# A change to a kernel

A Trainium2 kernel in raw Bass. Each change is traced through the code before it is run; then its result is given, and at the end why.

## The inputs

From the reference program:

~~~python
D_MODEL = 1024
BATCH = 1
SEQ = 256
DEPTH = 2
GRID_W = 64
CTX_LEN = 256
HEAD_DIM = 64
MLA_HEADS = D_MODEL // (2 * HEAD_DIM)
MLA_Q_RANK = 3 * D_MODEL // 8
MLA_KV_RANK = D_MODEL // 4
MLA_NOPE = HEAD_DIM
MLA_ROPE = HEAD_DIM // 2
MLA_QK = MLA_NOPE + MLA_ROPE
MLA_V = HEAD_DIM
NA_HEADS = D_MODEL // (2 * HEAD_DIM)
NA_WIN_ROWS = 8
NA_WIN_COLS = 16
D_IN = MLA_Q_RANK + MLA_KV_RANK + MLA_ROPE + 3 * NA_HEADS * HEAD_DIM
ROPE_THETA = 10000.0
Q_BLOCK = 128
CONV_WIDTH = 31
PEER_HEADS = 8
PEER_N_KEYS = 128
PEER_N_EXPERTS = PEER_N_KEYS * PEER_N_KEYS
PEER_TOPK = 16
PEER_KEY_DIM = 256
PEER_TOKEN_BLOCK = 128
EPS = 1e-6
CHUNK = 64
RMS_EPS = 1e-6
D_FF = 2816
DA_HEADS = 4
DA_HEAD_DIM = 64
DA_V_DIM = 2 * DA_HEAD_DIM
DA_WIDTH = DA_HEADS * DA_V_DIM
ML_HEADS = 4
ML_QK_DIM = 64
ML_V_DIM = 128
ML_WIDTH = ML_HEADS * ML_V_DIM
ML_CONV = 4
ML_QK_COLS = 2 * ML_HEADS * ML_QK_DIM
MIX_WIDTH = DA_WIDTH + ML_WIDTH
SPLIT_IDX = tuple(int(s) for s in np.cumsum(COLS)[:-1])
def setup_inputs(seed=0):
    out = dict(first_inputs(seed))
    for name, value in second_inputs(seed + 1).items():
        if name != "x":
            out[name + "_2"] = value
    return out
def setup_inputs(seed=0):
    import zlib
    import numpy as np
    out = dict(_drawn_inputs(seed))
    spreads = {}
    factors = {'g_norm1': 2.741,
     'mla_g_qa': 8.0,
     'mla_g_kva': 4.627,
     'mla_g_q': 8.0,
     'mla_g_k': 8.0,
     'na_g_q': 8.0,
     'na_g_k': 8.0,
     'na_rpb': 6.724,
     'conv_b_pw1': 18.234,
     'conv_b_ln': 8.297,
     'ml_conv_b_2': 7.95,
     'g_norm2': 3.027,
     'conv_b_dw': 8.0,
     'conv_g_ln': 2.979,
     'conv_b_pw2': 3.104}
    for name, (base, spread) in spreads.items():
        noise = np.random.default_rng([zlib.crc32(name.encode()), seed]).standard_normal(out[name].shape)
        drawn = base * np.exp(spread * noise) if base else spread * noise
        out[name] = jnp.asarray(drawn.astype(out[name].dtype))
    for name, factor in factors.items():
        out[name] = (out[name] * factor).astype(out[name].dtype)
    return out
~~~

## The kernel

This version passes the check below. Parts that the changes do not touch are left out, as marked.

~~~python
import itertools
import math
from collections import namedtuple
from contextlib import ExitStack
import numpy as np
import concourse.bass as bass
from concourse import mybir
F32 = mybir.dt.float32
F32R = mybir.dt.float32r
U32 = mybir.dt.uint32
ALU = mybir.AluOpType
ACT = mybir.ActivationFunctionType
AX_X = mybir.AxisListType.X
P = 128
D = 1024
KC = D // P
# ... lines 17 to 19 left out
GRID_W = 64
H = 8
# ... lines 22 to 25 left out
NKEY = 128
TOPK = 16
# ... lines 28 to 33 left out
LAYERS = 2
# ... lines 35 to 40 left out
HALF = D // 2
# ... lines 42 to 48 left out
PICKS = H * TB * TOPK
SPAN, LAST = 1, 4
TURNED = PICKS - LAST
GROUPS = TURNED // SPAN
PER_CHOICE = TOPK // SPAN
PER_HEAD = TB * PER_CHOICE
WEIGHED = GROUPS + LAST
CHOICES = TB * H
LEAD = 3
CHOOSE_AT = {3: 1, 9: 2, **{PER_CHOICE * i: i + TB for i in range(1, CHOICES - TB)}}
QUERY_AT = {2: 1, 6: 2, **{PER_HEAD * (h - LEAD) + PER_CHOICE: h for h in range(LEAD, H)}}
LATE_BANKS = [2, 3]
# ... lines 61 to 67 stand in the diff
COL_GROUPS = 4
COL_WIDTH = P // COL_GROUPS
COLS_FIRST = 144
ALL_BANKS = [4, 5, 6, 7, 0, 1, 2, 3]
AHEAD = 4
SOFTMAX_AHEAD = AHEAD - 1
SEAM_PRODUCTS = 6
def columns():
    at, out = 0, {}
    sizes = [("c", 8), ("c_ctx", 8), ("b_ada", LAYERS * 48), ("g_norm1", LAYERS * 8), ("g_norm2", LAYERS * 8),
             ("g_qa", 3), ("g_kva", 2), ("g_q", 1), ("g_k", 1), ("na_g_q", 1), ("na_g_k", 1),
             ("b_pw1", 16), ("w_dw", 8 * TAPS), ("b_dw", 8), ("g_ln", 8), ("b_ln", 8), ("b_pw2", 8),
             ("gains", LAYERS * 48), ("subln", LAYERS), ("ml_w", LAYERS * 4 * ML_TAPS), ("ml_b", LAYERS * 4),
             ("ml_g", LAYERS), ("b_i", LAYERS), ("b_f", LAYERS), ("lam", LAYERS * 256)]
# ... lines 82 to 86 left out
def constants():
    at, out = 0, {}
    for name, n in [("ident", P), ("ones", P), ("zeros", P), ("pair", P), ("iota", P), ("rot_da", P),
# ... lines 90 to 95 left out
for _l in range(LAYERS):
# ... lines 97 to 161 left out
def attention_order(items, pair):
    order = [("S", i) for i in range(AHEAD)]
    for i in range(items + 1):
        if i < items:
            order.append(("T", i))
        if i >= pair and i % pair == 0:
            order.append(("O", i // pair - 1))
# ... lines 169 to 171 left out
def softmax_order(items, pair):
    order = [("S", i) for i in range(SOFTMAX_AHEAD)]
    for i in range(items + 1):
        if i < items:
            order.append(("T", i))
        if i >= pair and i % pair == 0:
            order.append(("O", i // pair - 1))
# ... lines 179 to 181 left out
def make_plan():
# ... lines 183 to 187 left out
        before, plan.bank_set = plan.bank_set, banks
# ... lines 189 to 271 left out
    for c in range(KC):
        pair = plan.tiles(2)
        a["t_pw1"] += pair
        a["pw1"].append(plan.product(pair[1]))
# ... lines 276 to 291 left out
    for l in range(LAYERS):
# ... lines 293 to 309 left out
def bass_two_blocks(nc, stream, mod_rows_in, c_rows, x_cols, ctx_cols, cols_in, const_in, tab_attn, tab_mix, rpb_windows, keys_in, gain_rows,
                    experts, out):
# ... lines 312 to 314 left out
    with ExitStack() as ctx:
# ... lines 316 to 319 left out
        weights = sb("weights", [P, SLOTS, D])
# ... lines 321 to 323 left out
        w_hi = sb("w_hi", [P, 2, D], F32R)
        w_lo = sb("w_lo", [P, 2, D], F32R)
        a_hi = sb("a_hi", [P, KC, T], F32R)
        a_lo = sb("a_lo", [P, KC, T], F32R)
# ... lines 328 to 331 left out
        mod = sb("mod", [P, LAYERS, 48, 2])
        gain = sb("gain", [P, 5, KC])
        cond = sb("cond", [P, KC, COL_WIDTH])
        mod_rows = sb("mod_rows", [P, 4, HALF])
# ... lines 336 to 354 left out
        def carve(sizes):
# ... lines 356 to 359 left out
            assert at <= T * NKEY, at
            return got
        A = carve([("a2", KC * S2), ("ctx", KC * T), ("cq", 3 * T), ("ckv", 2 * S2), ("kr", S2),
                   ("qn", 4 * T), ("kn", 4 * S2), ("vn", 4 * S2), ("qm", H * T), ("km", H * S2), ("vm", 4 * S2),
                   ("tab", 2 * T + TB * T), ("nb", TB * H * T), ("oT", KC * T), ("pt", 2 * 4 * T), ("spare", D)])
# ... lines 365 to 382 left out
        shifted = A["a2"][:, AHEAD * S2:2 * AHEAD * S2].rearrange("p (b k) -> p b k", b=AHEAD)
        rope_tmp = A["ctx"][:, 0:S2]
        kv_rstd = A["ctx"][:, S2:2 * S2]
        p_turn = [A[name][:, 4 * T * e:4 * T * (e + 1)].rearrange("p (k t) -> p k t", k=4)
                  for name in ("ctx", "pt") for e in range(2)]
        R = carve([("keys", 2 * H * NKEY), ("hb", TB * D), ("q", LEAD * 2 * T), ("s", LEAD * TB * 2 * NKEY),
# ... lines 389 to 395 stand in the diff
        score = R["s"].rearrange("p (r b e k) -> p r b e k", r=LEAD, b=TB, e=2)
        score2 = R["s2"].rearrange("p (b e k) -> p b e k", b=TB, e=2)
        top_v = R["tv"].rearrange("p (b e k) -> p b e k", b=TB, e=2)
        top_i = R["ti"].bitcast(U32).rearrange("p (b e k) -> p b e k", b=TB, e=2)
        top_f = R["tf"].rearrange("p (b e k) -> p b e k", b=TB, e=2)
        cand = R["cand"].rearrange("p (b k) -> p b k", b=TB)
        cand2 = R["cand2"].rearrange("p (b k) -> p b k", b=TB)
        best = R["bv"].rearrange("p (b k) -> p b k", b=TB)
        best_p = R["bp"].bitcast(U32).rearrange("p (b k) -> p b k", b=TB)
        ab_u = R["ab"][:, 0:64].bitcast(U32).rearrange("p (e n) -> p e n", e=2)
        ab_f = R["ab"][:, 64:128].rearrange("p (e b k) -> p e b k", e=2, b=TB)
        eq = R["eq"].rearrange("p (b k a) -> p b k a", b=TB, k=TOPK)
        pick = R["res"].rearrange("p (e b k) -> p e b k", e=2, b=TB)
# ... lines 409 to 416 stand in the diff
        PAD = T + TAPS - 1
        V = carve([("diags", EARLY_TAPS * P), ("pad", KC * PAD), ("acc", KC * T), ("sg", 4 * T), ("tmp", 2 * T), ("rows", 3 * D)])
        padded = V["pad"].rearrange("p (c t) -> p c t", c=KC)
        tap_diags = [R[name][:, P * k:P * (k + 1)] for name, n in (("keys", EARLY_TAPS), ("uv", TAP_ROWS * KC)) for k in range(n)]
        assert len(tap_diags) >= TAPS * len(TAPPED)
        acc = V["acc"].rearrange("p (c t) -> p c t", c=KC)
# ... lines 423 to 439 left out
        gains_post = arena[:, T * NKEY - len(BLOCKS) * D:].rearrange("p (s n) -> p s n", n=D)
# ... lines 441 to 451 left out
        halves = lambda a: [a[:, 0:D], a[:, D:2 * D]]
        c_row = mod_flat[:, 0:D]
        row_ring = halves(A["oT"]) + halves(A["pt"]) + [A["spare"], mod_flat[:, D:2 * D], A["ctx"][:, D:2 * D]]
        late_rows = [V["rows"][:, D * k:D * (k + 1)] for k in range(3)] + \
            [R["uv"][:, D * (TAP_ROWS + k):D * (TAP_ROWS + k + 1)] for k in range(LATE_ROWS - 3)]
        mod_at = [(l, m) for l, first, end in ADA_PARTS[1:] for m in range(4 * first, 4 * end)]
        W_BASE, F_BASE = {}, {}
        for f in range(2 * LAYERS):
# ... lines 460 to 462 left out
        for f in range(2 * LAYERS):
# ... lines 464 to 469 left out
        hi_ready = sem("hi_ready")
# ... lines 471 to 508 left out
        nb_ready = sem("nb_ready")
        max_ready = sem("max_ready")
        exp_ready = sem("exp_ready")
        probs_ready = sem("probs_ready")
        logits_ready = sem("logits_ready")
        gate_exp = sem("gate_exp")
# ... lines 515 to 520 stand in the diff
        weighed = sem("weighed")
        diag_ready = sem("diag_ready")
        v_used = sem("v_used")
        y_copied = sem("y_copied")
        act_ready = sem("act_ready")
        w_ready = sem("w_ready")
# ... lines 527 to 581 left out
        def landed(l, pick_no):
            before = l * len(range(pick_no % PAIR_RING, PICKS, PAIR_RING))
            return 16 * (before + pick_no // PAIR_RING + 1)
# ... lines 585 to 587 left out
        squared = {"peer0": sq[:, :], "late0": sq[:, :], "conv": R["uv"][:, (TAP_ROWS - 2) * D:TAP_ROWS * D],
# ... lines 589 to 650 left out
        def _(pool):
# ... lines 652 to 658 left out
            def rest_of_rows():
                pool.wait_ge(v_used, PICKS)
                for k in range(LATE_ROWS):
                    pool.dma_start(late_rows[k], mod_rows_in[EARLY_ROWS + k]).then_inc(late_landed, 16)
            def attn():
# ... lines 664 to 672 left out
                for b in range(TB):
# ... lines 674 to 677 left out
                    pool.tensor_tensor(nb[:, b], nb[:, b], mask.to_broadcast([P, T // GRID_W, H, GRID_W]), ALU.add).then_inc(nb_ready, 1)
                weight_rows(BIAS_AT[-1], EARLY_ROWS)
            def peer(l):
                base = PICKS * l
                for k in range(PICKS):
                    if k % TOPK == 0:
                        pool.wait_ge(expert_ready, CHOICES * l + k // TOPK + 1)
                    if base + k >= PAIR_RING:
                        pool.wait_ge(v_used, base + k - PAIR_RING + 1)
# ... lines 687 to 694 stand in the diff
                if name == "attn":
                    attn()
                elif name == "peer":
                    peer(k)
                elif name == "conv":
                    rest_of_rows()
        @block.scalar
        def _(act):
# ... lines 703 to 744 left out
            def root(pr, key):
                inverse_root(pr, rstd[:, NORMS[key] % 2, norm_cols.get(key, slice(0, T))], D)
# ... lines 747 to 750 left out
            def split_high_half(pl, i, o, half):
                t, _ = stream_tile(pl, i, o)
                part = slice(HALF * half, HALF * (half + 1))
                act.activation(w_hi[:, o % 2, part], weights[:, t.unit, part], ACT.Copy).then_inc(hi_ready, 1)
# ... lines 755 to 760 left out
            def row_root_of(n, b, row, scale, eps):
                act.activation(x_tok[:, b, :], row, ACT.Square,
# ... lines 763 to 769 left out
            def pre_row(s, b):
# ... lines 771 to 774 left out
                row_root_of(2 * s, b, old_rows(s, b), 1.0 / D, "eps")
            def scale_last(s):
                act.wait_ge(rows_rooted, TB * (2 * s + 1))
                act.activation(scaled_rows(s)[:, 1, HALF:D], old_rows(s, 1)[:, HALF:D], ACT.Copy,
                               scale=row_root[:, 2, 1:2]).then_inc(scaled_second, 1)
            def post_rows(s, done, count, halved):
                scale, eps = (4.0 / D, "eps4") if halved else (1.0 / D, "eps")
# ... lines 782 to 785 left out
            def mix_high_half(l, o, half):
                t = PL["mix", l]["t", MIX_SPLIT[o][0], MIX_SPLIT[o][1]]
                part = slice(HALF * half, HALF * (half + 1))
                act.activation(w_hi[:, o % 2, part], weights[:, t.unit, part], ACT.Copy).then_inc(mix_hi, 1)
# ... lines 790 to 805 left out
            def split_high_input(key, pl, gain_col):
                for c in range(KC):
# ... lines 808 to 813 left out
                    act.activation(a_hi[:, c, :], bank(pr)[:, T * i:T * (i + 1)], ACT.Copy,
# ... lines 815 to 912 left out
            def peer(l):
                pl = PL["peer", l]
                key = f"peer{l}"
                base = PICKS * l
# ... lines 917 to 920 left out
                act.dma_start(R["keys"], keys_in[l]).then_inc(keys_loaded, 16)
# ... lines 922 to 931 left out
                def first_head(b, products, pr):
# ... lines 933 to 935 left out
                    for half, row in enumerate(pl["rows"][2 * b:2 * b + 2]):
                        copy_product(row, h_rows[:, b, HALF * half:HALF * (half + 1)], bank(row))
# ... lines 938 to 944 left out
                def diagonals(n):
                    act.wait_ge(weighed, WEIGHED * l + n + 1)
                    for k in range(SPAN * n, SPAN * (n + 1)):
                        if base + k >= DIAGS:
                            act.wait_ge(v_used, base + k - DIAGS + 1)
                        act.activation(diag[:, k % DIAGS, :], const("ident"), ACT.Copy,
                                       scale=act_w[:, k:k + 1]).then_inc(diag_ready, 1)
# ... lines 952 to 970 left out
                for k in range(TURNED, PICKS):
                    gelu(k, k + 1)
                act.preload_act_table_set(ROOT_SET)
                act.wait_ge(v_used, base + PICKS - TOPK)
                for half in range(2):
                    act.activation(y_rows[:, half, :], ps[:, half, :], ACT.Copy).then_inc(y_copied, 1)
            def conv_phase():
# ... lines 978 to 1002 left out
                inverse_root(pl["var"], rstd[:, 0, :], D)
                act.preload_act_table(ACT.Silu)
                for c in range(KC):
                    act.wait_ge(centred, 3 + c)
                    act.activation(a_in[:, c, :], acc[:, c, :], ACT.Silu, bias=col("b_ln", c)).then_inc(conv_act, 1)
                act.preload_act_table_set(ROOT_SET)
            def ffn(f):
                pl = PL["ffn", f]
# ... lines 1011 to 1016 stand in the diff
                start_split(pl, 1)
                split_high_half(pl, 0, 1, 0)
                pre_row(s, 0)
                split_high_half(pl, 0, 1, 1)
                pre_row(s, 1)
                act.preload_act_table(ACT.Silu)
                split_high_input(("ffn", f), pl, lambda c: col("gains", 48 * l + 32 * j + c))
                if s == 0:
                    act.wait_ge(y_copied, 2 * TB * LAYERS)
# ... lines 1026 to 1190 left out
        def _(pe):
# ... lines 1192 to 1224 left out
            def ada_block(part, q, i=0):
# ... lines 1226 to 1228 left out
                for m, t in enumerate(tiles[4 * q:4 * q + 4]):
                    loaded(t, i)
                    for j in range(2):
                        k = 2 * m + j
                        rows = slice(COL_WIDTH * (k % COL_GROUPS), COL_WIDTH * (k % COL_GROUPS + 1))
                        ins = pe.matmul(bank(pr)[rows, :], cond[:, k, :], weights[:, t.unit, HALF * j:HALF * (j + 1)],
# ... lines 1235 to 1263 left out
            def attn():
                pl = PL["attn"]
                def head_sums(j):
                    rows, src, width = heads[j][0:3]
                    pe.wait_ge(head_sq, j + 1)
                    for c, pr in enumerate(pl["hn"][j]):
                        ones = const("ones", slice(0, rows), 0, rows) if width == QK else const("pair")
# ... lines 1271 to 1397 left out
            def turn_rows(s, products, chunks, second):
                for pr in products:
                    claim(pr)
                if s:
                    for _ in range(SEAM_PRODUCTS):
                        pe.matmul(bank(products[3]), const("ident"), con[:, 0:HALF], start=True, stop=True)
# ... lines 1404 to 1418 left out
            def first_matrix(pl, i, o, count, dst, chunks=None):
                t, turn = stream_tile(pl, i, o)
                for k in range(KC):
# ... lines 1422 to 1426 left out
                    pe.matmul(dst, w_hi[:, o % 2, cut], a_hi[:, k, :], start=(k == 0), stop=False)
                    pe.matmul(dst, w_hi[:, o % 2, cut], a_lo[:, k, :], start=False, stop=False)
                    ins = pe.matmul(dst, w_lo[:, o % 2, cut], a_hi[:, k, :], start=False, stop=(k == KC - 1))
# ... lines 1430 to 1432 left out
            def y_rows_of(tb, half, o, b, start):
                at = slice(P * tb, P * (tb + 1))
                cut = slice(HALF * half, HALF * (half + 1))
                for n, (v, w) in enumerate(((v_hi, w_hi), (v_lo, w_hi), (v_hi, w_lo))):
# ... lines 1437 to 1454 left out
            def peer(l):
                pl = PL["peer", l]
                base = PICKS * l
# ... lines 1458 to 1470 left out
                    finish(ins, pr)
                def values(n):
                    b = n % PER_HEAD // PER_CHOICE
                    for k in range(SPAN * n, SPAN * (n + 1)):
                        pe.wait_ge(diag_ready, TURNED * l + k + 1)
# ... lines 1476 to 1482 stand in the diff
                def first_head(b, tiles, products, pr, key):
                    for e, (t, q) in enumerate(zip(tiles, products)):
                        claim(q)
                        linear(t, bank(q)[:, 0:P], lambda k: a_in[:, k, block_cols[b]],
                               chunks=FEEDS[key] if e == 0 else None).then_inc(tile_done[t.unit], 1)
# ... lines 1488 to 1495 left out
                    for half, row in enumerate(pl["rows"][2 * b:2 * b + 2]):
                        turn(row, [(bank(row)[:, P * c:P * (c + 1)], a_in[:, 4 * half + c, block_cols[b]], P)
# ... lines 1498 to 1520 left out
                if l == LAYERS - 1:
# ... lines 1522 to 1596 left out
            def mix(l):
# ... lines 1598 to 1605 left out
                def split_columns(what, c):
# ... lines 1607 to 1609 left out
                    for k in range(KC):
# ... lines 1611 to 1615 left out
                        pe.matmul(dst, w_hi[:, o % 2, cut], a_hi[:, k, :], start=(k == 0), stop=False)
                        pe.matmul(dst, w_hi[:, o % 2, cut], a_lo[:, k, :], start=False, stop=False)
                        ins = pe.matmul(dst, w_lo[:, o % 2, cut], a_hi[:, k, :], start=False, stop=(k == KC - 1))
# ... lines 1619 to 1636 left out
                def values_of(what, y0):
                    def part(m):
                        o = MIX_SPLIT.index((what, m))
                        for j in range(2):
                            k = 2 * m + j
                            cut = slice(HALF * j, HALF * (j + 1))
                            split_landed(o, j)
                            for b in range(TB):
                                at = slice(P * b, P * (b + 1))
                                for n, (a, w) in enumerate(((a_hi, w_hi), (a_lo, w_hi), (a_hi, w_lo))):
# ... lines 1647 to 1703 left out
                def output(k):
# ... lines 1705 to 1707 left out
                    for b in range(TB):
                        for half in range(2):
                            ins = pe.matmul(ps[:, 2 * b + half, :], y_t[:, k, P * b:P * (b + 1)],
                                            weights[:, t.unit, HALF * half:HALF * (half + 1)],
# ... lines 1712 to 1725 left out
        def _(dve):
            order = {"n": 0, "i": None, "per": 0}
            def link(ins):
                ins.then_inc(dve_order, 1)
                order["n"] += 1
                n = order["n"]
                dve.wait_ge(dve_order, n if order["i"] is None else order["i"] * order["per"] + n)
            def looped(i, per):
                order.update(i=i, per=per, n0=order["n"])
            def unlooped(times):
                assert order["n"] - order["n0"] == order["per"], order
# ... lines 1737 to 1740 left out
            def gains(part):
                l = ADA_PARTS[part][0]
                for k, m, e, g in ([(0, 8, 0, "g_norm1"), (1, 8, 1, "g_norm1")], [(2, 32, 0, "g_norm2")],
                                   [(3, 8, 0, "g_norm1")], [(4, 32, 0, "g_norm2")])[part]:
                    ins = dve.scalar_tensor_tensor(out=gain[:, k, :], in0=mod[:, l, m:m + 8, e], scalar=1.0,
                                                   in1=col(g, 8 * l, 8), op0=ALU.add, op1=ALU.mult)
                link(ins)
            def ada(part):
# ... lines 1749 to 1753 left out
                ins = dve.tensor_tensor(mod[:, l, first:first + n],
                                        bank(pr)[:, 0:2 * n].rearrange("p (m e) -> p m e", e=2), bias, ALU.add)
# ... lines 1756 to 1771 left out
            def add_bias(l, first, n):
                link(dve.tensor_tensor(mod[:, l, first:first + n, 0], mod[:, l, first:first + n, 0],
                                       col("b_ada", 48 * l + first, n), ALU.add))
# ... lines 1775 to 1785 left out
            def split_low_half(key, pl, i, o, half):
# ... lines 1787 to 1789 left out
                part = slice(HALF * half, HALF * (half + 1))
                dve.tensor_tensor(w_lo[:, o % 2, part], weights[:, t.unit, part],
                                  w_hi[:, o % 2, part].bitcast(F32), ALU.subtract) \
# ... lines 1793 to 1796 left out
            def split_low_input(key, pl, gain_col):
                for c in range(KC):
# ... lines 1799 to 1801 left out
                    ins = dve.scalar_tensor_tensor(out=a_lo[:, c, :], in0=bank(pr)[:, T * i:T * (i + 1)],
                                                   scalar=gain_col(c), in1=a_hi[:, c, :].bitcast(F32), op0=ALU.mult,
# ... lines 1804 to 1813 left out
            def mix_low_half(l, o, half):
                t = PL["mix", l]["t", MIX_SPLIT[o][0], MIX_SPLIT[o][1]]
                part = slice(HALF * half, HALF * (half + 1))
                dve.wait_ge(mix_hi, 2 * (SPLITS * l + o) + half + 1)
                dve.tensor_tensor(w_lo[:, o % 2, part], weights[:, t.unit, part],
                                  w_hi[:, o % 2, part].bitcast(F32), ALU.subtract) \
# ... lines 1820 to 1824 left out
            def scale_half(s):
                dve.wait_ge(rows_rooted, TB * (2 * s + 1))
                dve.tensor_scalar(scaled_rows(s)[:, 1, 0:HALF], old_rows(s, 1)[:, 0:HALF], row_root[:, 2, 1:2],
# ... lines 1828 to 1838 left out
            def post_rows(s):
# ... lines 1840 to 1844 left out
                for b in range(TB):
                    dve.wait_ge(rows_rooted, TB * (2 * s + 1) + b + 1)
                    link(dve.scalar_tensor_tensor(out=x_tok[:, b, :], in0=y_tok(b), scalar=row_root[:, 3, b:b + 1],
                                                  in1=gains_post[:, s, :], op0=ALU.mult, op1=ALU.mult))
                    dve.tensor_tensor(h_tok[:, b, :], h_tok[:, b, :], x_tok[:, b, :], ALU.add).then_inc(rows_added, 1)
# ... lines 1850 to 1854 left out
            def attn():
# ... lines 1856 to 1871 left out
                link(dve.tensor_scalar(q_gain[:, 1:2], col("g_q"), exp_scale_m, None, ALU.mult))
# ... lines 1873 to 1884 left out
                def rope(products, src):
                    for c, pr in enumerate(products):
# ... lines 1887 to 1891 left out
                        link(dve.tensor_tensor(x, x, cos_m[NOPE:QK].unsqueeze(1).to_broadcast([ROPE, 2, T]), ALU.mult))
                        wait_taken(dve, pr)
                        ins = dve.tensor_tensor(x, x, tmp, ALU.add)
                        if c < len(products) - 1:
                            link(ins)
# ... lines 1897 to 1914 left out
                def row_max(i):
# ... lines 1916 to 1920 left out
                    else:
                        s = shifted[:, i % AHEAD, :]
                        by_row = lambda x: x[:, 0:T].rearrange("p (r k) -> p r k", k=GRID_W)
                        link(dve.tensor_tensor_reduce(by_row(s), by_row(bank(pr)), nb[:, qb, :, h - H, :], -1.0, HIGHEST,
                                                      ALU.add, ALU.min, raw_max[:, i:i + 1]))
                        taken(dve.tensor_tensor_reduce(s[:, T:S2].rearrange("p (b n) -> p b n", b=2),
                                                       bank(pr)[:, T:S2].rearrange("p (b n) -> p b n", b=2),
                                                       const("zeros").unsqueeze(1).to_broadcast([P, 2, P]), -1.0,
                                                       raw_max[:, i:i + 1], ALU.add, ALU.min, neg_max[:, i:i + 1]), pr)
                        wait_taken(dve, pr)
                        dve.sem_inc(max_ready, 1)
                def normalise(i):
# ... lines 1933 to 1936 left out
                    link(dve.reciprocal(row_sum[:, i:i + 1], row_sum[:, i:i + 1]))
# ... lines 1938 to 1945 left out
                for m, pr in enumerate(pl["out"]):
                    wait_product(dve, pr)
                    x = h_res[:, m, block_cols[0]]
                    taken(dve.scalar_tensor_tensor(out=x, in0=bank(pr)[:, 0:P], scalar=mod[:, 0, 16 + m, 0:1],
                                                   in1=x, op0=ALU.mult, op1=ALU.add), pr)
                wait_taken(dve, pl["out"][7])
            def peer(l):
                pl = PL["peer", l]
                base = PICKS * l
# ... lines 1955 to 1957 left out
                def late_add(m):
# ... lines 1959 to 1962 left out
                    if l == 0:
                        dve.scalar_tensor_tensor(out=x, in0=y, scalar=mod[:, 0, 16 + m, 0:1], in1=x, op0=ALU.mult,
                                                 op1=ALU.add).then_inc(late_added, 1)
                    else:
                        tmp = pw_tmp[:, m % 2, 0:P]
                        link(dve.tensor_scalar(tmp, y, col("b_pw2", m), mod[:, 1, 16 + m, 0:1], ALU.add, ALU.mult))
                        dve.tensor_tensor(x, x, tmp, ALU.add).then_inc(late_added, 1)
# ... lines 1970 to 1973 left out
                def top16(rows):
                    for values, scratch, top, index in rows:
                        ins = dve.max(top[:, 0:8], values)
                    link(ins)
# ... lines 1978 to 1981 left out
                    link(ins)
                    for values, scratch, top, index in rows:
                        ins = dve.max(top[:, 8:16], scratch)
                    link(ins)
                    for values, scratch, top, index in rows:
                        ins = dve.max_index(index[:, 8:16], top[:, 8:16], scratch)
                    link(ins)
                def choose(c):
# ... lines 1990 to 1994 left out
                    link(dve.tensor_tensor(cand[:, b].rearrange("p (i j) -> p i j", i=TOPK),
                                           top_v[:, b, 0, :].unsqueeze(2).to_broadcast([P, TOPK, TOPK]),
                                           top_v[:, b, 1, :].unsqueeze(1).to_broadcast([P, TOPK, TOPK]), ALU.add))
# ... lines 1998 to 2003 left out
                    link(dve.tensor_scalar(places[:, 1, b], best_p[:, b], 15, None, ALU.bitwise_and))
                    link(dve.tensor_copy(ab_f[:, :, b], places[:, :, b]))
                    for e in range(2):
                        link(dve.tensor_tensor(eq[:, b], const("iota", a=0, b=TOPK).unsqueeze(1)
# ... lines 2008 to 2010 left out
                        link(dve.tensor_tensor(eq[:, b], eq[:, b], top_f[:, b, e, :].unsqueeze(1)
                                               .to_broadcast([P, TOPK, TOPK]), ALU.mult))
                        link(dve.reduce_sum(pick[:, e, b], eq[:, b], AX_X))
                    dve.scalar_tensor_tensor(out=expert[:, TOPK * c:TOPK * (c + 1)], in0=pick[:, 0, b],
                                             scalar=float(NKEY), in1=pick[:, 1, b], op0=ALU.mult,
                                             op1=ALU.add).then_inc(expert_ready, 1)
                def settle(c):
                    part = gate[:, TOPK * c:TOPK * (c + 1)]
                    dve.wait_ge(gate_exp, CHOICES * l + c + 1)
                    link(dve.reduce_sum(R["inv"], part, AX_X))
                    link(dve.reciprocal(R["inv"], R["inv"]))
                    link(dve.tensor_tensor(part, part, R["inv"].to_broadcast([P, TOPK]), ALU.mult))
# ... lines 2023 to 2031 stand in the diff
                        slice(TURNED + n - GROUPS, TURNED + n - GROUPS + 1)
# ... lines 2033 to 2044 stand in the diff
                    late_add(m)
                normed(f"late{l}", pl["late_norm"], 1)
                for n in range(GROUPS):
                    if n % PER_CHOICE == 0 and n < TB * PER_CHOICE:
                        wait_taken(dve, pl["rows"][2 * n // PER_CHOICE + 1])
# ... lines 2050 to 2057 left out
                dots(GROUPS, TURNED, TURNED + 1)
                weigh(GROUPS - 1)
                for k in range(TURNED, PICKS):
                    if k + 1 < PICKS:
                        dots(GROUPS, k + 1, k + 2)
                    weigh(GROUPS + k - TURNED)
                    add_row(k)
                    if k == TURNED and l == 0:
                        ada_rows(2)
# ... lines 2067 to 2073 stand in the diff
                for j, pr in enumerate(pl["back"]):
                    wait_product(dve, pr)
                    for i in range(2):
                        c = 2 * j + i
                        ins = dve.scalar_tensor_tensor(out=h_res[:, c, :], in0=bank(pr)[:, T * i:T * (i + 1)],
                                                       scalar=mod[:, l, 40 + c, 0:1], in1=h_res[:, c, :],
                                                       op0=ALU.mult, op1=ALU.add)
                    taken(ins, pr)
                if l < LAYERS - 1:
                    wait_taken(dve, pl["back"][3])
            def conv_phase():
# ... lines 2085 to 2090 left out
                def gate(c):
                    pr = pl["pw1"][c]
                    dve.wait_ge(sig_ready, c + 1)
                    ins = dve.scalar_tensor_tensor(out=padded[:, c, half:half + T], in0=bank(pr)[:, 0:T],
                                                   scalar=col("b_pw1", c), in1=sig[:, c % 4, :], op0=ALU.add,
# ... lines 2096 to 2100 left out
                def taps(chunks, between=()):
                    for j in range(TAPS):
                        for c in chunks:
                            x = padded[:, c, j:j + T]
                            w = col("w_dw", TAPS * c + j)
                            if j == 0:
                                ins = dve.tensor_scalar(acc[:, c, :], x, w, col("b_dw", c), ALU.mult, ALU.add)
                            else:
                                dve.wait_ge(tap_done, done[0] - len(chunks) + 1)
                                ins = dve.scalar_tensor_tensor(out=acc[:, c, :], in0=x, scalar=w, in1=acc[:, c, :],
                                                               op0=ALU.mult, op1=ALU.add)
# ... lines 2112 to 2120 left out
                assert done[0] == TAPS * (KC - len(TAPPED))
# ... lines 2122 to 2127 left out
                taken(dve.scalar_tensor_tensor(out=acc, in0=bank(pr)[:, 0:T].unsqueeze(1).to_broadcast([P, KC, T]),
                                               scalar=-1.0 / D, in1=acc, op0=ALU.mult, op1=ALU.add), pr)
# ... lines 2130 to 2137 left out
                for m, pr in enumerate(pl["pw2"]):
                    wait_product(dve, pr)
                    tmp = pw_tmp[:, m % 2, 0:P]
                    taken(dve.tensor_scalar(tmp, bank(pr)[:, 0:P], col("b_pw2", m), mod[:, 1, 16 + m, 0:1], ALU.add,
# ... lines 2142 to 2144 left out
                    dve.tensor_tensor(x, x, tmp, ALU.add).then_inc(chunk_added, 1)
# ... lines 2146 to 2192 left out
            def mix(l):
# ... lines 2194 to 2203 left out
                link(dve.tensor_tensor(tmp, lam[:, :, 0, :], lam[:, :, 1, :], ALU.mult))
# ... lines 2205 to 2208 left out
                def gate_parts():
# ... lines 2210 to 2212 left out
                    dve.tensor_scalar(g(0), bank(pr)[rows, 0:T], col("b_i", l, rows=rows), None, ALU.add)
                    taken(dve.tensor_scalar(g(1), bank(pr)[forget, 0:T], col("b_f", l, rows=forget), None, ALU.add), pr)
# ... lines 2215 to 2218 left out
                    link(dve.memset(g(5), 1.0))
                def gate_sums():
                    dve.wait_ge(gate_ln, l + 1)
                    link(dve.tensor_tensor(g(4), g(4), g(3), ALU.subtract))
                    link(dve.tensor_tensor_scan(g(3), g(5), g(4), 0.0, ALU.mult, ALU.add))
                    link(dve.tensor_tensor(g(6), g(0), g(3), ALU.subtract))
                    link(dve.tensor_tensor_scan(g(9), g(6), g(6), 0.0, ALU.max, ALU.max))
# ... lines 2226 to 2228 left out
                def tap(d):
                    for c in range(4):
                        if d == 0:
                            wait_taken(dve, pl["z", 8 + c])
                            ins = dve.tensor_scalar(conv[:, c, :], z[:, 8 + c, :], col("ml_w", 16 * l + 4 * c + 3),
                                                    col("ml_b", 4 * l + c), ALU.mult, ALU.add)
                        else:
                            ins = dve.scalar_tensor_tensor(out=conv[:, c, d:T], in0=z[:, 8 + c, 0:T - d],
                                                           scalar=col("ml_w", 16 * l + 4 * c + 3 - d),
                                                           in1=conv[:, c, d:T], op0=ALU.mult, op1=ALU.add)
                    if d < ML_TAPS - 1:
                        link(ins)
                    else:
                        ins.then_inc(ml_conv, 1)
                def rotate(c):
# ... lines 2244 to 2249 left out
                    link(dve.tensor_tensor(x, x, cos_d.unsqueeze(1).to_broadcast([P, 2, T]), ALU.mult))
                    wait_taken(dve, pr)
                    ins = dve.tensor_tensor(x, x, tmp, ALU.add)
# ... lines 2253 to 2258 left out
                dve.scalar_tensor_tensor(out=neg_lam, in0=small[:, 35:36], scalar=-lam_init,
                                         in1=small[:, 34:35], op0=ALU.add, op1=ALU.subtract)
                mix_low(l, 4)
                dve.wait_ge(gate_e, l + 1)
                dve.tensor_scalar(g(2), g(2), 1.0, None, ALU.add).then_inc(gate_e1, 1)
# ... lines 2264 to 2286 left out
                def row_max(i):
# ... lines 2288 to 2291 left out
                    for c, part in enumerate((pr, second)):
                        ins = dve.tensor_tensor_reduce(shift[:, c, :], bank(part)[:, 0:T], da_mask[:, i % TB, :], -exp_scale_n,
                                                       HIGHEST, ALU.add, ALU.min, da_stat[:, i % AHEAD, 2 + c:3 + c])
# ... lines 2295 to 2298 left out
                def difference(i):
                    st = da_stat[:, i % AHEAD]
                    dve.wait_ge(da_exp, 8 * l + i + 1)
                    link(dve.reciprocal(st[:, 4:6], st[:, 4:6]))
                    dve.tensor_scalar(st[:, 6:7], st[:, 5:6], neg_lam, None, ALU.mult)
                    link(dve.tensor_scalar(da_dif[:, i % AHEAD, :], da_pr[:, i % AHEAD, 0, :], st[:, 4:5], None, ALU.mult))
                    dve.scalar_tensor_tensor(out=da_dif[:, i % AHEAD, :], in0=da_pr[:, i % AHEAD, 1, :], scalar=st[:, 6:7],
                                             in1=da_dif[:, i % AHEAD, :], op0=ALU.mult, op1=ALU.add) \
                        .then_inc(da_probs, 1)
                def chunk_arguments(h):
                    pr = pl["spread", h]
                    wait_product(dve, pr)
                    dve.tensor_tensor(ml_arg[:, h % 2], bank(pr)[:, 0:T].unsqueeze(1).to_broadcast([P, TB, T]),
                                      causal, ALU.add).then_inc(ml_arg_ready, 1)
# ... lines 2313 to 2321 left out
                def chunk_head(h):
# ... lines 2323 to 2325 left out
                    link(dve.tensor_tensor(den, bank(pr)[:, T:2 * T], ml_emn[:, h % 2, :], ALU.max))
                    link(dve.scalar_tensor_tensor(out=den, in0=bank(pr)[:, T:2 * T], scalar=-1.0, in1=den,
                                                  op0=ALU.mult, op1=ALU.max))
                    link(dve.reciprocal(den, den))
                    taken(dve.tensor_tensor(y_t[:, DA_H + h, :], bank(pr)[:, 0:T], den, ALU.mult), pr)
                def pair_norm(c):
# ... lines 2332 to 2336 left out
                    if c >= 2:
                        link(ins)
# ... lines 2339 to 2383 left out
def column_tile(w, m):
# ... lines 2385 to 2387 left out
    return out.transpose(1, 0, 2).reshape(P, D)
def gate_columns(w):
    out = np.zeros((D, P), np.float32)
# ... lines 2391 to 2393 left out
def value_tile(w, m):
    return w.reshape(4, 2, P, 512)[m].transpose(1, 0, 2).reshape(P, D)
def wide_tile(w, k):
    out = np.zeros((P, D), np.float32)
    out[:, 0:w.shape[1]] = w[P * k:P * (k + 1)]
    return out
def lay_out_stream(w, n_tiles):
    stream = np.zeros((n_tiles, P, D), np.float32)
# ... lines 2402 to 2451 left out
    for l in range(LAYERS):
# ... lines 2453 to 2467 left out
    assert at[0] == n_tiles, (at[0], n_tiles)
    return stream
def lay_out_columns(w):
    out = np.zeros((P, NCOL), np.float32)
    def put(name, v, k=0, row=0):
        a = COL[name][0] + k
        out[row:row + v.shape[0], a:a + v.shape[1]] = v
# ... lines 2475 to 2493 left out
    for l in range(LAYERS):
# ... lines 2495 to 2499 left out
    put("b_f", w["ml_gate_b_2"][:, 4:8].T, row=FORGET_AT)
    return out
def shape_constants():
    con = np.zeros((P, NCON), np.float32)
    def put(name, v, row=0):
        a = CON[name][0]
        con[row:row + v.shape[0], a:a + v.shape[1]] = v
# ... lines 2507 to 2514 left out
    put("pair", np.kron(np.eye(2), np.ones((64, 64))).astype(np.float32))
# ... lines 2516 to 2523 left out
    row, column = (t // GRID_W).astype(np.float32), (t % GRID_W).astype(np.float32)
    inv = (1.0 / (THETA ** (np.arange(ROPE // 4, dtype=np.float32) / (ROPE // 4)))).astype(np.float32)
    ang = np.concatenate([row[:, None] * inv, column[:, None] * inv], axis=1).T
    tab_attn = np.zeros((P, 2 * T + TB * T), np.float32)
    for half in range(2):
# ... lines 2529 to 2545 left out
def kernel(**inputs):
# ... lines 2547 to 2554 left out
    arrays = {
        "stream": lay_out_stream(w, plan.index),
        "mod_rows_in": np.ascontiguousarray(np.concatenate(
            [w["w_ada"][l][:, 512 * first:512 * end].T.reshape(-1, P, D) for l, first, end in ADA_PARTS[1:]])),
        "c_rows": np.ascontiguousarray(np.broadcast_to(w["c"].reshape(1, D), (P, D))),
# ... lines 2560 to 2567 left out
        "keys_in": np.ascontiguousarray(
            w["peer_sub_keys"].reshape(LAYERS, 2 * H, NKEY, P).transpose(0, 3, 1, 2).reshape(LAYERS, P, 2 * H * NKEY)),
    }
    arrays["gain_rows"] = np.ascontiguousarray(
        np.broadcast_to(w["norm_gains_2"].reshape(2 * len(BLOCKS), D)[1::2], (P, len(BLOCKS), D)))
    for l in range(LAYERS):
        arrays[f"experts{l}"] = np.ascontiguousarray(np.concatenate([w["peer_u"][l], w["peer_v"][l]], axis=1))
    nc = bacc.Bacc("TRN2", target_bir_lowering=False, num_devices=1, dynamic_dma_scratch_size=4096)
    given = {name: nc.dram_tensor(name, a.shape, F32, kind="ExternalInput").ap() for name, a in arrays.items()}
    args = [a for name, a in given.items() if not name.startswith("experts")]
# ... lines 2578 to 2583 left out
~~~

## The check

Each version is built for the chip and then run in the instruction-level simulator with its race detector on. The run must end, and the outputs must be finite and agree with the reference within bounds. A version can fail by a data race, a semaphore race, a deadlock, NaN or inf, wrong values, a read of memory that it has not written, or a refusal by the build. The simulator fills memory that was never written with NaN and refuses most reads of bytes that still belong to an earlier tile.

## Change 1, to the kernel above

~~~diff
--- before.py
+++ after.py
@@ -61,7 +61,8 @@
 LATE_SLOT = 7
 TAPPED = [6, 7]
 EARLY_TAPS = 16
-PAIR_RING = 10
+ARENA_PAIRS = 10
+PAIR_RING = ARENA_PAIRS + 4
 TAP_ROWS = 8
 DIAGS = 8
 ADA_PARTS = [(0, 0, 4), (0, 4, 12), (1, 0, 4), (1, 4, 12)]
@@ -389,7 +390,7 @@
                    ("s2", TB * 2 * NKEY), ("tv", 64), ("ti", 64), ("tf", 64), ("cand", TB * 256), ("cand2", TB * 256),
                    ("bv", 32), ("bp", 32), ("ab", 128), ("eq", TB * 256), ("res", 64), ("inv", 1), ("idx", PICKS),
                    ("gate", PICKS), ("raw", PICKS), ("act", PICKS), ("w", PICKS), ("diag", DIAGS * P),
-                   ("uv", PAIR_RING * 2 * D)])
+                   ("uv", ARENA_PAIRS * 2 * D)])
         sub_keys = R["keys"].rearrange("p (m n) -> p m n", m=2 * H)
         h_rows = R["hb"].rearrange("p (b n) -> p b n", b=TB)
         pq = R["q"].rearrange("p (r e t) -> p r e t", r=LEAD, e=2)
@@ -409,8 +410,16 @@
         expert = R["idx"].bitcast(U32)
         gate, act_raw, act_out, act_w = R["gate"], R["raw"], R["act"], R["w"]
         diag = R["diag"].rearrange("p (r n) -> p r n", r=DIAGS)
-        pair_ring = R["uv"].rearrange("p (r n) -> p r n", r=PAIR_RING)
-        u_part, v_part = pair_ring[:, :, 0:D], pair_ring[:, :, D:2 * D]
+        arena_pairs = R["uv"].rearrange("p (r n) -> p r n", r=ARENA_PAIRS)
+        split_pairs = [w_hi[:, :, :].rearrange("p r n -> p (r n)"), w_lo[:, :, :].rearrange("p r n -> p (r n)"),
+                       a_hi[:, :, :].rearrange("p c t -> p (c t)"), a_lo[:, :, :].rearrange("p c t -> p (c t)")]
+        def pair_of(k):
+            r = k % PAIR_RING
+            return arena_pairs[:, r, :] if r < ARENA_PAIRS else split_pairs[r - ARENA_PAIRS]
+        def rows_of_pair(k):
+            r = k % PAIR_RING
+            pair = arena_pairs[:, r, :] if r < ARENA_PAIRS else split_pairs[r - ARENA_PAIRS].bitcast(F32)
+            return pair[:, 0:D], pair[:, D:2 * D]
         y_rows = sq[:, :].rearrange("p (b n) -> p b n", b=2 * TB)
         act_ring = sq[:, 0:2 * T].rearrange("p (b t) -> p b t", b=2)
         v_full = sq[:, 2 * T:4 * T].rearrange("p (b t) -> p b t", b=2)
@@ -515,6 +524,7 @@
         keys_loaded = sem("keys_loaded")
         rows_ready = sem("rows_ready")
         expert_ready = sem("expert_ready")
+        assert all(k % PAIR_RING < ARENA_PAIRS for k in range(TURNED, PICKS))
         pair_landed = [sem(f"pair_landed{r}") for r in range(PAIR_RING)]
         dot_done = sem("dot_done")
         gelu_done = sem("gelu_done")
@@ -687,8 +697,9 @@
                     if l == 0 and k == LATE_SLOT:
                         last = PL["peer", l]["t_late"][KC - 1]
                         pool.wait_ge(tile_done[last.unit], last.first)
+                    rounded = k % PAIR_RING >= ARENA_PAIRS
                     pool.indirect_dma_start(
-                        out=pair_ring[:, k % PAIR_RING, :], out_offset=None, in_=experts[l],
+                        out=pair_of(k), out_offset=None, in_=experts[l].bitcast(F32R) if rounded else experts[l],
                         in_offset=bass.IndirectOffsetOnAxis(ap=expert[:, k:k + 1], axis=0)) \
                         .then_inc(pair_landed[k % PAIR_RING], 16)
             for name, k in phases:
@@ -1011,6 +1022,7 @@
                 l, j = f // 2, f % 2
                 s = BLOCKS.index(("ffn", f))
                 if s == 0:
+                    act.wait_ge(v_used, PICKS * LAYERS - LAST)
                     open_split(f)
                 if PART_BASE["ffn", f]:
                     act.wait_ge(part_used, PART_BASE["ffn", f])
@@ -1476,7 +1488,7 @@
                         pe.wait_ge(pair_landed[k % PAIR_RING], landed(l, k))
                         for half in range(2):
                             ins = pe.matmul(ps[:, 2 * b + half, :], diag[:, k % DIAGS, :],
-                                            v_part[:, k % PAIR_RING, HALF * half:HALF * (half + 1)],
+                                            rows_of_pair(k)[1][:, HALF * half:HALF * (half + 1)],
                                             start=(k == TOPK * b), stop=(k == (TURNED if b == TB - 1 else PICKS - TOPK * (TB - 1 - b)) - 1),
                                             skip_group_check=True)
                         ins.then_inc(v_used, 1)
@@ -2023,9 +2035,9 @@
                 def dots(n, first, end):
                     b = n % PER_HEAD // PER_CHOICE
                     for k in range(first, end):
-                        u = u_part[:, k % PAIR_RING, :]
+                        u = rows_of_pair(k)[0]
                         dve.wait_ge(pair_landed[k % PAIR_RING], landed(l, k))
-                        dve.scalar_tensor_tensor(out=u, in0=u, scalar=1.0, in1=h_rows[:, b, :], op0=ALU.mult,
+                        dve.scalar_tensor_tensor(out=pair_of(k)[:, 0:D], in0=u, scalar=1.0, in1=h_rows[:, b, :], op0=ALU.mult,
                                                  op1=ALU.mult, accum_out=act_raw[:, k:k + 1]).then_inc(dot_done, 1)
                 def weigh(n):
                     part = slice(SPAN * n, SPAN * (n + 1)) if n < GROUPS else \
@@ -2033,12 +2045,12 @@
                     dve.wait_ge(gelu_done, WEIGHED * l + n + 1)
                     dve.tensor_tensor(act_w[:, part], act_out[:, part], gate[:, part], ALU.mult).then_inc(weighed, 1)
                 def add_row(k):
-                    row, w = v_part[:, k % PAIR_RING, :], act_w[:, k:k + 1]
+                    row, w = rows_of_pair(k)[1], act_w[:, k:k + 1]
                     dve.wait_ge(weighed, WEIGHED * l + GROUPS + k - TURNED + 1)
                     if k == TURNED:
                         link(dve.tensor_scalar(row, row, w, None, ALU.mult))
                     else:
-                        link(dve.scalar_tensor_tensor(out=row, in0=row, scalar=w, in1=v_part[:, (k - 1) % PAIR_RING, :],
+                        link(dve.scalar_tensor_tensor(out=row, in0=row, scalar=w, in1=rows_of_pair(k - 1)[1],
                                                       op0=ALU.mult, op1=ALU.add))
                 choose(0)
                 for m in range(KC):
@@ -2067,7 +2079,7 @@
                 dve.wait_ge(v_used, base + TURNED)
                 for half in range(2):
                     dve.tensor_tensor(y_rows[:, 2 + half, :], ps[:, 2 + half, :],
-                                      v_part[:, (PICKS - 1) % PAIR_RING, HALF * half:HALF * (half + 1)], ALU.add) \
+                                      rows_of_pair(PICKS - 1)[1][:, HALF * half:HALF * (half + 1)], ALU.add) \
                         .then_inc(y_copied, 1)
                 dve.wait_ge(y_copied, 2 * TB * (l + 1))
                 dve.sem_inc(v_used, LAST)
~~~

### Trace

**Step 1. The hunks in order.**
- Constants: `PAIR_RING` goes from 10 to 14; `ARENA_PAIRS = 10` keeps the old number.
- Carve: `uv` is now `ARENA_PAIRS * 2 * D`.
- Views: `pair_ring`, `u_part`, `v_part` give way to `pair_of(k)` and `rows_of_pair(k)`; slots 10 to 13 lie in `w_hi`, `w_lo`, `a_hi`, `a_lo`.
- Semaphores: an assert on the last picks, and four more `pair_landed`.
- Pool: the gather writes `pair_of(k)`, with an F32R view of `experts[l]` for slots 10 to 13.
- Scalar `ffn`: new wait `v_used >= PICKS * LAYERS - LAST` before `open_split`.
- Tensor `values`: moving operand from `rows_of_pair(k)[1]`.
- Vector `dots`, `add_row` and the closing add: operands through the new helpers.

**Step 2. Constants and space.** T is 256, TB is 2, PICKS is 8·2·16 = 256, TURNED 252. `uv` keeps 10·2048 = 20480 floats. Before it the carve holds 11969, total 32449, under `T * NKEY` = 32768. No new buffer is allocated. `w_hi` and `w_lo` hold 2·1024 = 2048 floats per partition, `a_hi` and `a_lo` 8·256 = 2048, so each takes exactly one pair of 2·D. All flattened dimensions are contiguous. The assert covers 252 to 255: 252 = 14·18, so slots 0 to 3, all below 10; it holds.

**Step 3. Does the reuse wait match the new ring?** Pool waits `v_used >= base + k - PAIR_RING + 1`.
- Layer 0, k = 0 to 13: no reuse wait; each slot is fresh. k = 10 uses `w_hi`; its index column was covered by `expert_ready >= 1` at k = 0.
- k = 14: needs pick 0, waits for 1. k = 24: slot 10, waits for 11, which is pick 10.
- k = 255: slot 3, waits for 242, which is pick 241 in slot 3.

Layer 1, k = 0 waits only for 243, yet slot 0 was last used by pick 252. Is that a hole? Before the count, k = 0 also waits `expert_ready >= CHOICES + 1`. That increment comes from the first `choose` of layer 1 on the Vector queue, after layer 0's `dve.wait_ge(y_copied, 2 * TB * (l + 1))` and `dve.sem_inc(v_used, LAST)`. All layer 0 users are finished by then, and k = 14 onwards has its predecessor in layer 1. The `expert_ready` line closes it.

**Step 4. Landing counts.** `landed` uses `range(pick_no % PAIR_RING, PICKS, PAIR_RING)`. Slot 0 has 19 picks per layer (0 to 252), slot 10 has 18 (10 to 248). Layer 1, pick 10: 16·(18 + 0 + 1) = 304, exactly the 19th landing. Pick 252 in layer 0: 16·19 = 304. A slot is refilled only after its previous landing was waited for by its readers, so a semaphore never carries two transfers at once.

**Step 5. Is a split pair free of readers before the gather overwrites it?** The chain is: landed, `dots` (`dot_done`), gelu (`gelu_done`), `weigh` (`weighed`), `diagonals` (`diag_ready`), then two matmuls and `v_used`. The Vector write into the u half precedes the PE read of the v half through semaphores, so `v_used` covers both. Picks 252 to 255, which the Vector engine handles without PE, never touch these buffers.

**Step 6. Who else uses the four buffers?** The printed users are `split_high_half`, `split_low_half`, the input splits, `first_matrix`, `y_rows_of` and `mix`, all parts of the later blocks. The first Scalar writer is behind `if s == 0`, where the new wait stands before `open_split(f)`. Value: 512 − 4 = 508. Layer 0 gives 252 by PE plus 4 by Vector, layer 1 gives 256 + 252 = 508 when its last matmul completes. Could the Vector's second LAST meet it early? That increment stands after `dve.wait_ge(v_used, base + TURNED)`, also 508, so no. For the low halves, `mix_low_half` prints its wait on the high half; the matching wait of `split_low_half` is left out. The Vector queue had passed the 508 wait in any case.

**Step 7. Can the new wait hang?** Scalar reaches it after its own `peer(1)`, with all diagonals and both `y_copied` copies issued. PE needs only those diagonals and landed pairs to reach 508, and Vector's `y_copied` is satisfied too. Nothing Scalar issues after the wait feeds either, on the printed lines.

**Step 8. Operand rules.** The matmul takes `diag` in F32 and the pair bitcast to F32, so both match. `dots` reads F32 and writes the same bytes through an F32R output, element for element in place; the product is not read again, and `accum_out` stays F32 in `act_raw`. The gather has F32R on both sides. The Trainium skill says in its DMA page that a float32r destination always casts, and that casting belongs to the GpSimd queue; this gather is `pool.indirect_dma_start`, so the engine is right.

**Step 9. Precision.** If that cast rounds, 4 of 14 picks carry rounded u and v rows. The skill page gives no size for the rounding, and the bounds are not printed. The error would be small per row, but layer 0's sum feeds layer 1's top-16 choice, so a near tie could flip. This stays open as a modest risk.

**Step 10. The last picks move from slots 2–5 to 0–3.** `add_row(k)` reads `rows_of_pair(k - 1)`: 253 reads slot 0, 255 reads slot 2, and the closing add reads slot 3; all are F32 arena views. `uv` rows 0 to 7 also hold `tap_diags` and the conv `squared` rows, which are slots 0 to 3. The old tail already overlapped slots 2 and 3. Slots 0 and 1 newly hold live tail data, and the waits of the tap writers are left out. `rest_of_rows` waits `v_used >= PICKS`, which comes after the closing adds. `gains_post` starts at 26624, `uv` offset 14655, so slots 7 to 9: last picks 245 to 247, earlier than the former 247 to 249.

**Step 11. Other places.** `LATE_SLOT` 7 still names arena slot 7 and is met at k = 7 before slots 8 and 9. Four more semaphores are taken; the total cannot be formed from the printed lines.

**Step 12. Weighing.** No printed line gives a certain fault. The riskiest new access is the gather into `w_hi` through `a_lo` ahead of the later splits, closed by `act.wait_ge(v_used, PICKS * LAYERS - LAST)`. Remaining doubts, in order: rounding through the F32R gather, a tail overlap with hidden early writers in slots 0 and 1, and a builder rule on the F32R view. The forecast is a pass.

Verdict before the run: it passes the check (chance of passing: 76 in 100).

### Result

The version passed the check.

## Why change 1 passed

A near version failed with a data race:

~~~text
RaceCondition: Single-core race (core 0)
WRITE(w_hi) without proper synchronization with prior op READ(w_hi) which is PE instruction #2414, but this WRITE is only synchronized with PE instructions through #2405.
Prior Instruction I-11275 :  PE Matmult wait:S[pair_landed10]>=576 out=[dt.float32@ps_set+1024:[[4096, 128], [1, 512]]] in=[dt.float32@w_hi_set+1024:[[2048, 128], [1, 512]], dt.float32@arena_set+10945:[[32768, 128], [1, 128]]] start_tensor_calc=False stop_tensor_calc=False tile_size=(128, 128) tile_position=(0, 0) 
[cut]
~~~

From that version to this one:

~~~diff
--- before.py
+++ after.py
@@ -1023,4 +1023,5 @@
                 s = BLOCKS.index(("ffn", f))
                 if s == 0:
+                    act.wait_ge(v_used, PICKS * LAYERS - LAST)
                     open_split(f)
                 if PART_BASE["ffn", f]:
~~~

The weak place is the hand-back of `w_hi` from layer 1's pick ring to the splits of the first ffn. Slot 10 lies in `w_hi`; its last pick is 10 + 14·17 = 248, whose matmuls wait for 16·(18 + 17 + 1) = 576 on `pair_landed10`, the value in the near version's message.

Without the added wait, Scalar's highest printed `v_used` wait is in `diagonals`: k = 251 gives 256 + 251 − 8 + 1 = 500, pick 243. The later `base + PICKS - TOPK` asks only for 496. With two matmuls per pick, #2405 as pick 243's last makes #2414 pick 248's first, which fits the message exactly. The printed part of the message, which is cut, does not name the writing instruction; the printed writers of `w_hi` outside the pick ring are Scalar's `ACT.Copy` lines, and the repair stands in Scalar's stream.

`act.wait_ge(v_used, PICKS * LAYERS - LAST)` asks for 508 = 256 + 252, so pick 248 (count 505) and every other split-buffer pick is done before `open_split(f)`. Vector's second `LAST` cannot fake this, since it follows `dve.wait_ge(v_used, base + TURNED)`, also 508.

The deciding rule comes from the code and the message: a buffer that another engine reads may be rewritten only after a wait that covers that engine's last read.

The trace in hindsight. The forecast was right. Step 6 decided it: the 508 wait before `open_split(f)`, with the check that Vector's `LAST` cannot reach it early. It did not count what Scalar already waited for (500), so it did not show that the line was needed.



Step 6 leans on left-out lines for `open_split`, the block order and `split_low_half`'s wait; step 10 on the tap writers; step 7 on unseen Scalar work. The pass settles for the checker step 9's rounding doubt, step 10's overlap in slots 0 and 1, and the F32R view. What the rounding does on the chip is not run.

To carry over. When idle buffers are lent to a ring, count the ring's last reader of each and check that the next owner's engine waits for that count; a wait for a smaller count on the same semaphore does not cover it.
